# A change to a kernel

A Trainium2 kernel in Tile. Each change is traced through the code before it is run; then its result is given, and at the end why.

## The inputs

From the reference program:

~~~python
D_MODEL = 1024
BATCH = 1
SEQ = 1024
DEPTH = 1
DEC_BATCH = 8
DEC_SEQ = 1
PAST_LEN = 256
PAGE_SIZE = 128
HEAD_DIM = 64
HPG = 4
GROUPS = ((128, 1), (512, 4), (2048, 16))
N_HEADS = len(GROUPS) * HPG
ATTN_W = N_HEADS * HEAD_DIM
ATTN_OUT_W = HPG * HEAD_DIM
D_CONV = D_MODEL
CONV_K = 31
D_FF = int(math.ceil(8 * D_MODEL / 3 / 256)) * 256
D_PLE = 256
N_BUCKETS = 32
MAX_DIST = 2048
BLK = 128
EPS = 1e-6
NEG = -1e30
SCALE = HEAD_DIM ** -0.5
IN_SPLITS = (ATTN_W, 2 * ATTN_W, 3 * ATTN_W, 3 * ATTN_W + 2 * D_CONV)
IN_W = 3 * ATTN_W + 2 * D_CONV + 2 * D_MODEL
kernel_name = 'hybrid_dilated_attn_conformer_conv_decoder_step'
_drawn_inputs = setup_inputs
def setup_inputs(seed: int = 0) -> dict:
    key = jax.random.key(seed)
    ks = jax.random.split(key, 32)
    f32 = jnp.float32
    def nrm(k, shape, scale):
        return scale * jax.random.normal(k, shape, f32)
    def gain(k, shape):
        return 1.0 + 0.05 * jax.random.normal(k, shape, f32)
    cl = [min(w, PAST_LEN) for (w, _) in GROUPS]
    return {
        'x_prompt': nrm(ks[0], (BATCH, SEQ, D_MODEL), 1.0),
        'x_sample': nrm(ks[1], (DEC_BATCH, DEC_SEQ, D_MODEL), 1.0),
        'p_prompt': nrm(ks[2], (DEPTH, BATCH, SEQ, D_PLE), 1.0),
        'p_sample': nrm(ks[3], (DEPTH, DEC_BATCH, DEC_SEQ, D_PLE), 1.0),
        'cache_kv_w128': nrm(ks[4], (DEPTH, DEC_BATCH, cl[0], 2, HPG, HEAD_DIM), 1.0),
        'cache_kv_w512': nrm(ks[5], (DEPTH, DEC_BATCH, cl[1], 2, HPG, HEAD_DIM), 1.0),
        'cache_kv_w2048': nrm(ks[6], (DEPTH, DEC_BATCH, cl[2], 2, HPG, HEAD_DIM), 1.0),
        'state_conv': nrm(ks[7], (DEPTH, DEC_BATCH, CONV_K - 1, D_CONV), 0.5),
        'rel_bias': nrm(ks[8], (N_BUCKETS, N_HEADS), 0.5),
        'norm_mix_pre': gain(ks[9], (DEPTH, D_MODEL)),
        'w_in': nrm(ks[10], (DEPTH, D_MODEL, IN_W), D_MODEL ** -0.5),
        'conv_w': nrm(ks[11], (DEPTH, CONV_K, D_CONV), CONV_K ** -0.5),
        'conv_b': nrm(ks[12], (DEPTH, D_CONV), 0.02),
        'conv_ln_g': gain(ks[13], (DEPTH, D_CONV)),
        'conv_ln_b': nrm(ks[14], (DEPTH, D_CONV), 0.02),
        'w_conv_out': nrm(ks[15], (DEPTH, D_CONV, D_MODEL), D_CONV ** -0.5),
        'w_attn_out': nrm(ks[16], (DEPTH, ATTN_OUT_W, D_MODEL), ATTN_OUT_W ** -0.5),
        'w_out': nrm(ks[17], (DEPTH, D_MODEL, D_MODEL), D_MODEL ** -0.5),
        'norm_mix_post': gain(ks[18], (DEPTH, D_MODEL)),
        'norm_ffn_pre': gain(ks[19], (DEPTH, D_MODEL)),
        'w_ffn_in': nrm(ks[20], (DEPTH, D_MODEL, 2 * D_FF), D_MODEL ** -0.5),
        'w_ffn_out': nrm(ks[21], (DEPTH, D_FF, D_MODEL), D_FF ** -0.5),
        'norm_ffn_post': gain(ks[22], (DEPTH, D_MODEL)),
        'ple_norm': gain(ks[23], (DEPTH, D_MODEL)),
        'w_ple_gate': nrm(ks[24], (DEPTH, D_MODEL, D_MODEL), D_MODEL ** -0.5),
        'w_ple_proj': nrm(ks[25], (DEPTH, D_PLE, D_MODEL), D_PLE ** -0.5),
    }
def setup_inputs(seed=0):
    import zlib
    import numpy as np
    out = dict(_drawn_inputs(seed))
    spreads = {}
    factors = {'conv_ln_b': 3.47, 'ple_norm': 23.245}
    for name, (base, spread) in spreads.items():
        noise = np.random.default_rng([zlib.crc32(name.encode()), seed]).standard_normal(out[name].shape)
        drawn = base * np.exp(spread * noise) if base else spread * noise
        out[name] = jnp.asarray(drawn.astype(out[name].dtype))
    for name, factor in factors.items():
        out[name] = (out[name] * factor).astype(out[name].dtype)
    return out
~~~

## The kernel

This version passes the check below. Parts that the changes do not touch are left out, as marked.

~~~python
from collections import deque
from contextlib import ExitStack
import numpy as np
import concourse.bass as bass
import concourse.tile as tile
from concourse import mybir
from concourse._compat import with_exitstack
from concourse.masks import make_identity
F32 = mybir.dt.float32
F32R = mybir.dt.float32r
AF = mybir.ActivationFunctionType
ALU = mybir.AluOpType
AX = mybir.AxisListType
P = 128
S = 1024
NS = 8
T = S + NS
D = 1024
KT = D // P
DFF = 2816
EPS = 1e-6
NEG = -1e30
GROUPS = ((128, 1), (512, 4), (2048, 16))
CH = ((0, 384), (384, 384), (768, 264))
CW = 384
SLOT = 1056
NSLOT = 33
NRAW = 3
NSPL = 4
HID = (2, 4, 4, 4, 4, 4)
@with_exitstack
def decoder_step(ctx: ExitStack, tc: tile.TileContext, ins, outs):
    nc = tc.nc
    PSUM = bass.MemoryType.PSUM
    def pool(name, bufs, space=None):
        if space is None:
            return ctx.enter_context(tc.tile_pool(name=name, bufs=bufs))
        return ctx.enter_context(tc.tile_pool(name=name, bufs=bufs, space=space))
    const = pool("const", 1)
    actp = pool("actp", NSLOT)
    rawp = pool("rawp", NRAW)
    splp = pool("splp", NSPL)
    scp = pool("scp", 6)
    rlp = pool("rlp", 4)
    colp = pool("colp", 4)
    dram = pool("dram", 1, bass.MemoryType.DRAM)
    psg = pool("psg", 3, PSUM)
    psa = pool("psa", 1, PSUM)
    uid = [0]
    def nm(s):
        uid[0] += 1
        return f"{s}_{uid[0]}"
    def act(s, dt=F32):
        return actp.tile([P, SLOT], dt, tag="act", name=nm(s))
    def sc(s, shape=(P, 512)):
        return scp.tile(list(shape), F32, tag="sc", name=nm(s))
    def rl(s):
        return rlp.tile([P, CW], F32, tag="rl", name=nm(s))
    def bank():
        return psg.tile([P, 512], F32, tag="g", name=nm("g"))
    ALLM = ["m", "S0", "S1", "PT", "O"]
    mtags = deque(ALLM)
    def misc():
        nonlocal mtags
        mtags.rotate(-1)
        return psa.tile([P, 512], F32, tag=mtags[-1], name=nm("m"))
    V, A, G, TE, SY = nc.vector, nc.scalar, nc.gpsimd, nc.tensor, nc.sync
# ... lines 68 to 70 left out
    w_in, w_conv_out, w_out = ins["w_in"], ins["w_conv_out"], ins["w_out"]
# ... lines 72 to 76 left out
    def scratch(name, shape):
        return dram.tile(list(shape), F32, name=name)
# ... lines 79 to 82 left out
    d_x1 = scratch("d_x1", (KT, P, T))
# ... lines 84 to 86 left out
    ident = const.tile([P, P], F32, name="ident")
    make_identity(nc, ident)
    ones1 = const.tile([P, 1], F32, name="ones1")
    V.memset(ones1, 1.0)
    onesD = const.tile([P, P], F32, name="onesD")
    V.memset(onesD, 1.0 / D)
    mhalf = const.tile([P, 4], F32, name="mhalf")
    V.memset(mhalf, -0.5)
    ysp = const.tile([P, KT, NS], F32, name="ysp")
    taps = const.tile([P, KT, 31], F32, name="taps")
    vecs = const.tile([P, 8, KT], F32, name="vecs")
    NMs = [const.tile([P, 32], F32, name=f"nm{g}") for g in range(3)]
    Ls = [const.tile([P, 32], F32, name=f"l{g}") for g in range(3)]
    osm = const.tile([P, 2, NS], F32, name="osm")
    cc = const.tile([P, 44], F32, name="cc")
    (V_MIXPRE, V_CONVB, V_LNG, V_LNB, V_MIXPOST, V_FFNPRE, V_FFNPOST, V_PLE) = range(8)
    wq = []
    wt = {}
    w_emitted = [0, 0]
    def w_cols(w, c0, nk=KT):
        wq.append((w[c0 // P], nk))
        return len(wq) - 1
    def w_rows(w, k):
        wq.append((w[k * P:(k + 1) * P, :].rearrange("p (f m) -> p f m", m=P), 8))
        return len(wq) - 1
    raws = {}
    def ensure(i, ahead=2):
        i = min(i, len(wq) - 1)
        while w_emitted[0] <= min(i + ahead, len(wq) - 1):
            j = w_emitted[0]
            src, n = wq[j]
            r = rawp.tile([P, 8, P], F32, tag="raw", name=nm("raw"))
            SY.dma_start(r[:, :n], src)
            raws[j] = r
            w_emitted[0] += 1
            if w_emitted[0] - w_emitted[1] >= NRAW or w_emitted[1] <= i:
                split_next(i)
        while w_emitted[1] <= i:
            split_next(i)
    def split_next(i):
        j = w_emitted[1]
        if j > i or j not in raws:
            return
        r = raws.pop(j)
        n = wq[j][1]
        sp = splp.tile([P, 2, 8, P], F32R, tag="spl", name=nm("spl"))
        A.activation(sp[:, 0, :n], r[:, :n], AF.Copy)
        V.tensor_sub(sp[:, 1, :n], r[:, :n], sp[:, 0, :n].bitcast(F32))
        wt[j] = sp
        w_emitted[1] += 1
    def W(i):
        return wt[i]
    bg = deque()
    def pump(n):
        while n > 0 and bg:
            try:
                next(bg[0])
                n -= 1
            except StopIteration:
                bg.popleft()
    def drain_bg():
        pump(10 ** 9)
    def mm3(ps, n, hi_w, lo_w, xh, xl, first, last):
        TE.matmul(ps, hi_w, xh, start=first, stop=False)
        TE.matmul(ps, hi_w, xl, start=False, stop=False)
        TE.matmul(ps, lo_w, xh, start=False, stop=last)
    def gemm_bank(wi, xs, c, nk=KT):
        t0, n = CH[c]
        ps = bank()
        sp = W(wi)
        for k in range(nk):
            xh, xl = xs[k]
            mm3(ps[:, :n], n, sp[:, 0, k], sp[:, 1, k],
                xh[:, t0:t0 + n], xl[:, t0:t0 + n], k == 0, k == nk - 1)
        return ps
    def gemm_bank_rows(wis, f, xs, c):
        t0, n = CH[c]
        ps = bank()
        nk = len(wis)
        for k in range(nk):
            xh, xl = xs[k]
            sp = W(wis[k])
            mm3(ps[:, :n], n, sp[:, 0, f], sp[:, 1, f],
                xh[:, t0:t0 + n], xl[:, t0:t0 + n], k == 0, k == nk - 1)
        return ps
    def split_to(src, hi, lo, c):
        t0, n = CH[c]
        A.activation(hi[:, t0:t0 + n], src, AF.Copy)
        V.tensor_sub(lo[:, t0:t0 + n], src, hi[:, t0:t0 + n].bitcast(F32))
    def tok_blocks(c):
        n = CH[c][1]
        return [(b, b * P, min(P, n - b * P)) for b in range((n + P - 1) // P)]
    def token_rstd(acc, c):
        ps = misc()
        for b, o, n in tok_blocks(c):
            TE.transpose(ps[:n, o:o + P], acc[:, o:o + n], ident)
        cs = colp.tile([P, 3], F32, tag="col", name=nm("cs"))
        pv = ps[:, :CW].rearrange("p (b f) -> p b f", f=P)
        if c == 2:
            V.memset(cs, 1.0)
            V.tensor_reduce(cs[:, :2], pv[:, :2], axis=AX.X, op=ALU.add)
            V.tensor_reduce(cs[:NS, 2:3], pv[:NS, 2:3], axis=AX.X, op=ALU.add)
        else:
            V.tensor_reduce(cs, pv, axis=AX.X, op=ALU.add)
        r0 = colp.tile([P, 3], F32, tag="col", name=nm("r0"))
        V.tensor_scalar(r0, cs, 1.0 / D, EPS, op0=ALU.mult, op1=ALU.add)
        r1 = colp.tile([P, 3], F32, tag="col", name=nm("r1"))
        G.tensor_tensor(r1, r0, mhalf[:, :3], op=ALU.pow)
        return r1
    def bcast_cols(r1, c):
        rb = misc()
        for b, o, n in tok_blocks(c):
            TE.matmul(rb[:, o:o + n], r1[:n, b:b + 1].to_broadcast([n, P]), ident[:n, :n],
                      start=True, stop=True)
        return rb
    class SumSq:
        def __init__(self, c, slot=False):
            self.n, self.acc = CH[c][1], [None, None]
            self.pair = act("acc") if slot else None
        def add(self, f, src):
            n, e = self.n, f % 2
            if self.acc[e] is None:
                self.acc[e] = rl("acc") if self.pair is None else self.pair[:, e * CW:(e + 1) * CW]
                A.activation(self.acc[e][:, :n], src, AF.Square)
                return
            sq = sc("sq")
            A.activation(sq[:, :n], src, AF.Square)
            (G if e else V).tensor_add(self.acc[e][:, :n], self.acc[e][:, :n], sq[:, :n])
        def total(self):
            n = self.n
            V.tensor_add(self.acc[0][:, :n], self.acc[0][:, :n], self.acc[1][:, :n])
            return self.acc[0]
    def split_alt(src, hi, lo, c, f):
        t0, n = CH[c]
        A.activation(hi[:, t0:t0 + n], src, AF.Copy)
        (G if f % 2 else V).tensor_sub(lo[:, t0:t0 + n], src, hi[:, t0:t0 + n].bitcast(F32))
    def chunk_slots(name):
        sl = [act(name) for _ in range(4)]
        return sl, [sl[f // 2][:, f % 2 * CW:(f % 2 + 1) * CW] for f in range(KT)]
    def load_chunk(sl, src, c):
        t0, n = CH[c]
        for i, s in enumerate(sl):
            SY.dma_start(s[:, :2 * CW].rearrange("p (f t) -> p f t", t=CW)[:, :, :n],
                         src[2 * i:2 * i + 2, :, t0:t0 + n].rearrange("f p t -> p f t"))
    wi_pp = [w_rows(w_ple_proj, k) for k in range(2)]
    U0 = 2304
    wi_gate, wi_a, wi_qkv = {}, {}, {}
    triples = [(g, hp) for g in range(3) for hp in range(2)]
    for i in range(KT):
        wi_gate[i] = w_cols(w_in, U0 + D + i * P)
        wi_a[i] = w_cols(w_in, U0 + i * P)
        if i < 6:
            g, hp = triples[i]
            for j in range(3):
                wi_qkv[i, j] = w_cols(w_in, j * 768 + g * 256 + hp * P)
    wi_gB = [w_cols(w_in, U0 + 3 * D + i * P) for i in range(KT)]
    wi_gA = [w_cols(w_in, U0 + 2 * D + i * P) for i in range(KT)]
    wi_A = [w_rows(w_attn_out, k) for k in range(2)]
    wi_C = [w_cols(w_conv_out, i * P) for i in range(KT)]
    wi_O = [w_cols(w_out, i * P) for i in range(KT)]
    wi_ff = []
    h0 = 0
    for G_ in HID:
        gu = []
        for j in range(0, G_, 2):
            gu.append([(w_cols(w_ffn_in, (h0 + j + e) * P), w_cols(w_ffn_in, DFF + (h0 + j + e) * P))
                       for e in range(2)])
        wi_ff.append((gu, [w_rows(w_ffn_out, h0 + j) for j in range(G_)]))
        h0 += G_
    wi_P = [w_cols(w_ple_gate, i * P) for i in range(KT)]
    pin = [act("pT") for _ in range(2)]
    for k in range(2):
        SY.dma_start(pin[k][:, :T], pT_in[k])
    ensure(1, 0)
    SY.dma_start(vecs, ins["vecs"])
    def vec(v, f):
        return vecs[:, v, f:f + 1]
    xin = {}
    def load_x(c):
        xin[c] = chunk_slots("xin")
        load_chunk(xin[c][0], xT_in, c)
    load_x(0)
    ensure(2, 0)
    load_x(1)
    SY.dma_start(cc, ins["cc"])
    SY.dma_start(taps, ins["taps"])
    pTs = [(act("pTh", F32R), act("pTl", F32R)) for _ in range(2)]
    for c in range(3):
        t0, n = CH[c]
        for k in range(2):
            split_alt(pin[k][:, t0:t0 + n], pTs[k][0], pTs[k][1], c, k)
    hs = [(act("hh", F32R), act("hl", F32R)) for _ in range(KT)]
    def first_norm():
        for c in range(3):
            n = CH[c][1]
            xs = xin[c][1]
            sq = SumSq(c)
            for f in range(KT):
                sq.add(f, xs[f][:, :n])
# ... lines 286 to 303 left out
        t0, n = CH[c]
# ... lines 305 to 314 left out
    def setup():
# ... lines 316 to 338 left out
        tab = colp.tile([33, 12], F32, tag="tab", name="tab", bufs=1)
# ... lines 340 to 371 left out
        for half in range(2):
# ... lines 373 to 375 left out
            for s8 in range(8):
                s = half * 8 + s8
                g = (0,) * 8 + (1,) * 4 + (2, 0, 1, 2)
                TE.matmul(ps[:, s8 * 4:s8 * 4 + 4], oh[:33, s8 * P:(s8 + 1) * P],
                          tab[:, g[s] * 4:g[s] * 4 + 4], start=True, stop=True)
            V.tensor_copy(sbias[:, half * 32:(half + 1) * 32], ps[:, :32])
            yield
    biases = []
    sbias = const.tile([P, 64], F32, name="sbias")
    ys = [None] * KT
    ysum = [None]
    def conv(ct, z, t38):
        ya = act("y")
        yb = act("yb")
        V.tensor_scalar(ya[:, :S], z[:, 0:S], taps[:, ct, 0:1], vec(V_CONVB, ct), op0=ALU.mult, op1=ALU.add)
        yield
        V.tensor_scalar(yb[:, :S], z[:, 1:1 + S], taps[:, ct, 1:2], None, op0=ALU.mult)
        yield
        for j in range(2, 31):
            y = yb if j % 2 else ya
            V.scalar_tensor_tensor(y[:, :S], z[:, j:j + S], taps[:, ct, j:j + 1], y[:, :S],
                                   op0=ALU.mult, op1=ALU.add)
            yield
        V.tensor_add(ya[:, :S], ya[:, :S], yb[:, :S])
        V.scalar_tensor_tensor(ya[:, S:T], t38[:, 30:38], taps[:, ct, 30:31], ysp[:, ct],
                               op0=ALU.mult, op1=ALU.add)
        ys[ct] = ya
        if ct == 1:
            ysum[0] = act("ysum")
            G.tensor_add(ysum[0][:, :T], ys[0][:, :T], ya[:, :T])
        elif ct > 1:
            G.tensor_add(ysum[0][:, :T], ysum[0][:, :T], ya[:, :T])
        yield
    def pos_views(dst, src, g, t0, n):
        npr = min(n, S - t0)
        if g == 0:
            yield dst[:, t0:t0 + npr], src[:, :npr]
        elif g == 1:
            l0, nl = t0 // 4, npr // 4
            yield (dst[:, :S].rearrange("p (r l) -> p l r", r=4)[:, l0:l0 + nl, :],
                   src[:, :npr].rearrange("p (l r) -> p l r", r=4))
        else:
            l0, nl = t0 // 16, npr // 16
            dv = dst[:, :S].rearrange("p (j r i l) -> p l j i r", j=2, r=4, i=2)
            sv = src[:, :npr].rearrange("p (l j i r) -> p l j i r", j=2, i=2, r=4)
            for i in range(2):
                yield dv[:, l0:l0 + nl, :, i, :], sv[:, :, :, i, :]
        if npr < n:
            yield dst[:, S:T], src[:, npr:n]
    def stat_col(g, blk, head):
        if g == 0:
            return blk * 4 + head
        if g == 1:
            return (blk % 2) * 16 + head * 4 + blk // 2
        return (blk // 4) * 16 + head * 4 + blk % 4
    def o_view(o, g, blk):
        if g == 0:
            return o[:, blk * P:(blk + 1) * P]
        if g == 1:
            r, half = blk // 2, blk % 2
            return o[:, :S].rearrange("p (l r) -> p r l", r=4)[:, r, half * P:(half + 1) * P]
        j, r = blk // 4, blk % 4
        return o[:, :S].rearrange("p (l j i r) -> p j r i l", j=2, i=2, r=4)[:, j, r]
    def attn_steps(g, hp, qT, kT, vtok, oT, release):
        for blk in range(8):
# ... lines 441 to 443 left out
            def qk(blk=blk, prev=prev, ko=ko, st=st):
                k0 = (blk - 1) * P if prev else blk * P
                nk = 256 - ko
                sp = [psa.tile([P, 512], F32, tag=f"S{h}", name=nm("S")) for h in range(2)]
# ... lines 448 to 464 left out
            def pt(prev=prev, st=st):
                ps = psa.tile([P, 512], F32, tag="PT", name=nm("PT"))
# ... lines 467 to 478 left out
            def pv(blk=blk, prev=prev, st=st):
                ps = psa.tile([P, 512], F32, tag="O", name=nm("O"))
# ... lines 481 to 494 left out
    flight = deque()
    def attn_slot():
        new = steps.popleft() if steps else None
        if len(flight) > 1 and flight[1] is not None:
            flight[1][2]()
        if len(flight) > 1:
            flight.pop()
        if new is not None:
            new[0]()
        if flight and flight[0] is not None:
            flight[0][1]()
        flight.appendleft(new)
    def attn_busy():
        return bool(steps) or any(f is not None for f in flight)
    def qkv_out(i, j, src, dstT):
        g, hp = triples[i]
        ps = misc()
# ... lines 512 to 522 left out
    def kv_prompt_out(g, hp, dst, srcT):
        d = dst[g][hp]
        if g == 0:
            SY.dma_start(d, srcT[:, S - P:S])
        elif g == 1:
            SY.dma_start(d.rearrange("p (r l) -> p r l", r=4),
                         srcT[:, :S].rearrange("p (r l) -> p r l", r=4)[:, :, P:])
        else:
            SY.dma_start(d, srcT[:, :S])
    def to_tok(srcT, name):
        tok = act(name)
        for b0 in range(0, 8, 4):
            ps = misc()
            for e in range(4):
                TE.transpose(ps[:, e * P:(e + 1) * P], srcT[:, (b0 + e) * P:(b0 + e + 1) * P], ident)
            V.tensor_copy(tok[:, b0 * P:(b0 + 4) * P], ps)
        return tok
    held = {}
    def triple_bank(i, j, c):
        g, hp = triples[i]
        t0, n = CH[c]
        if c == 0:
            held[j] = act("qkv"[j] + "T")
        ps = gemm_bank(wi_qkv[i, j], hs, c)
        for dst, src in pos_views(held[j], ps, g, t0, n):
            A.activation(dst, src, AF.Copy, scale=0.125 if j == 0 else 1.0)
    def triple_done(i):
        g, hp = triples[i]
        qT, kT, vT = held[0], held[1], held[2]
        for j in range(3):
            qkv_out(i, j, None, held[j])
        vtok = to_tok(vT, "vtok")
        kv_prompt_out(g, hp, vTo, vT)
        kv_prompt_out(g, hp, kTo, kT)
        oT = act("oT")
        attn_steps(g, hp, qT, kT, vtok, oT, None)
    ohl = []
    def sample_attention():
        qkv = act("sq")
        SY.dma_start(qkv[:, :768], d_qkv[:, 0, :])
        score = colp.tile([P, 16, 4], F32, tag="score", name="score", bufs=1)
# ... lines 564 to 567 left out
        def load_kv(qi, t):
            kt = act("skv")
            kv = kt[:, :1024].rearrange("p (s f) -> p s f", s=4)
            if qi < 2:
                SY.dma_start(kv, c0[:, qi * 4:(qi + 1) * 4, t, :])
            elif qi == 2:
                SY.dma_start(kv, c1[:, :, 0, t, :])
            else:
                SY.dma_start(kv[:, 0], c2[:, 0, t, :])
                SY.dma_start(kt[:, 256:1024], d_qkv[:, 1 + t, :])
            return kt, kv
        def qv(g):
            return qkv[:, g * 256:(g + 1) * 256].rearrange("p (s f) -> p s f", s=1)
# ... lines 581 to 595 left out
        mx = colp.tile([P, 4], F32, tag="smx", name="smx", bufs=1)
        V.tensor_reduce(mx, score.rearrange("p s h -> p h s"), axis=AX.X, op=ALU.max)
        ps = misc()
        TE.transpose(ps[:4, :P], mx, ident)
        m4 = colp.tile([4, NS], F32, tag="m4", name="m4", bufs=1)
        V.tensor_reduce(m4, ps[:4, :P].rearrange("h (b k) -> h b k", k=16), axis=AX.X, op=ALU.max)
        m4x = colp.tile([4, NS, 16], F32, tag="m4x", name="m4x", bufs=1)
        V.tensor_copy(m4x, m4.rearrange("h (b o) -> h b o", o=1).to_broadcast([4, NS, 16]))
        ps = misc()
        TE.transpose(ps[:, :4], m4x.rearrange("h b k -> h (b k)"), ident[:4, :4])
        yield
        mb = colp.tile([P, 1, 4], F32, tag="mb", name="mb", bufs=1)
# ... lines 608 to 610 left out
        l4 = colp.tile([P, 4], F32, tag="l4", name="l4", bufs=1)
# ... lines 612 to 627 left out
        ps = misc()
# ... lines 629 to 633 left out
        rd = colp.tile([P, 16], F32, tag="srd", name="srd", bufs=1)
# ... lines 635 to 637 left out
    def combine():
# ... lines 639 to 643 left out
        for which, src in ((0, NMs), (1, Ls)):
# ... lines 645 to 667 left out
            if which == 0:
                M = act("cM")
# ... lines 670 to 687 left out
        fv = M[:16, 256:1024]
# ... lines 689 to 691 left out
        for hp in range(2):
# ... lines 693 to 712 left out
            V.tensor_copy(o3[0][:, S:T], osm[:, hp])
            hi, lo = act("oh", F32R), act("ol", F32R)
            A.activation(hi[:, :T], o3[0][:, :T], AF.Copy)
            V.tensor_sub(lo[:, :T], o3[0][:, :T], hi[:, :T].bitcast(F32))
            ohl.append((hi, lo))
            yield
    bg.append(setup())
    mtags = deque(["m"])
    for i in range(KT):
        sig = []
        for c in range(3):
            ensure(wi_gate[i] + (2 if c else 1))
            t0, n = CH[c]
            ps = gemm_bank(wi_gate[i], hs, c)
            s = rl("sg")
            A.activation(s[:, :n], ps[:, :n], AF.Sigmoid)
            sig.append(s)
            if i >= 6:
                attn_slot()
            pump(3)
        z = act("z")
        G.memset(z[:, :30], 0.0)
        t38 = colp.tile([P, 38], F32, tag="t38", name=nm("t38"), bufs=3)
        for c in range(3):
            ensure(wi_a[i] + 2)
            t0, n = CH[c]
            ps = gemm_bank(wi_a[i], hs, c)
            npr = min(n, S - t0)
            V.tensor_mul(z[:, 30 + t0:30 + t0 + npr], ps[:, :npr], sig[c][:, :npr])
            if c == 2:
                V.tensor_mul(t38, ps[:, 226:264], sig[c][:, 226:264])
            attn_slot()
            pump(2)
        ps = misc()
        TE.transpose(ps[:38, :P], t38, ident)
        r = sc("zrow", (38, P))
        V.tensor_copy(r, ps[:38, :P])
        SY.dma_start(cvp[:, i * P:(i + 1) * P], r[:30, :])
        SY.dma_start(cvs[:, 29, i * P:(i + 1) * P], r[30:38, :])
        bg.append(conv(i, z, t38))
        if i < 6:
            for j in range(3):
                for c in range(3):
                    ensure(wi_qkv[i, j] + 2)
                    triple_bank(i, j, c)
                    attn_slot()
                    pump(3)
            while attn_busy():
                attn_slot()
            triple_done(i)
        if i == 5:
            bg.append(sample_attention())
    while attn_busy():
        attn_slot()
    def layer_norm():
        for c in range(3):
            t0, n = CH[c]
            mb = misc()
            TE.matmul(mb[:, :n], onesD, ysum[0][:, t0:t0 + n], start=True, stop=True)
            sq = SumSq(c)
            for f in range(KT):
                yv = ys[f][:, t0:t0 + n]
                V.tensor_sub(yv, yv, mb[:, :n])
                sq.add(f, yv)
                if f % 2:
                    yield
            r1 = token_rstd(sq.total(), c)
            yield
            rb = bcast_cols(r1, c)
            for f in range(KT):
                yv = ys[f][:, t0:t0 + n]
                V.scalar_tensor_tensor(yv, yv, vec(V_LNG, f), rb[:, :n], op0=ALU.mult, op1=ALU.mult)
                s = sc("sw")
                A.activation(s[:, :n], yv, AF.Sigmoid, bias=vec(V_LNB, f))
                V.scalar_tensor_tensor(yv, yv, vec(V_LNB, f), s[:, :n], op0=ALU.add, op1=ALU.mult)
                yield
    bg.append(combine())
    bg.append(layer_norm())
    for wis, dst in ((wi_gB, d_gB), (wi_gA, d_gA)):
        for i in range(KT):
            for c in range(3):
                ensure(wis[i] + 2)
                t0, n = CH[c]
                ps = gemm_bank(wis[i], hs, c)
                s = rl("sg")
                A.activation(s[:, :n], ps[:, :n], AF.Sigmoid)
                SY.dma_start(dst[i, :, t0:t0 + n], s[:, :n])
                pump(4)
    drain_bg()
    ss = [(act("sh", F32R), act("sl", F32R)) for _ in range(KT)]
    def swish():
        for c in range(3):
            t0, n = CH[c]
            for f in range(KT):
                split_alt(ys[f][:, t0:t0 + n], ss[f][0], ss[f][1], c, f)
                yield
    bg.append(swish())
    ensure(wi_A[1])
    for c in range(3):
        t0, n = CH[c]
        for f in range(KT):
            ga = rl("ga")
            SY.dma_start(ga[:, :n], d_gA[f, :, t0:t0 + n])
            ps = gemm_bank_rows(wi_A, f, ohl, c)
            o = sc("mA")
            V.tensor_mul(o[:, :n], ps[:, :n], ga[:, :n])
            SY.dma_start(d_mA[f, :, t0:t0 + n], o[:, :n])
            pump(1)
    drain_bg()
    def blocks(wis, fn, per=4):
        for b0 in range(0, len(wis), per):
            blk = wis[b0:b0 + per]
            for c in range(3):
                for e, wi in enumerate(blk):
                    if c == 0:
                        ensure(wi, 2)
                    fn(b0 + e, wi, c)
                    if c == 2:
                        ensure(blk[0] + per + e, 2)
    mixs = [(act("mh", F32R), act("ml", F32R)) for _ in range(KT)]
    def c_bank(f, wi, c):
        t0, n = CH[c]
        gb, ma = rl("gb"), rl("ma")
        SY.dma_start(gb[:, :n], d_gB[f, :, t0:t0 + n])
        SY.dma_start(ma[:, :n], d_mA[f, :, t0:t0 + n])
        ps = gemm_bank(wi, ss, c)
        V.tensor_mul(gb[:, :n], ps[:, :n], gb[:, :n])
        V.tensor_add(gb[:, :n], gb[:, :n], ma[:, :n])
        split_to(gb[:, :n], mixs[f][0], mixs[f][1], c)
    blocks(wi_C, c_bank)
    chains = []
    def tick():
        for ch in list(chains):
            ch[1] -= 1
            if ch[1] <= 0:
                try:
                    ch[1] = next(ch[0])
                except StopIteration:
                    chains.remove(ch)
    def norm_chain(c, ms, sq, v_post, d_res, v_pre, dsts, d_save):
        t0, n = CH[c]
        sl, res = chunk_slots("res")
        load_chunk(sl, d_res, c)
        yield 1
        r1 = token_rstd(sq.total(), c)
        yield 1
        rb = bcast_cols(r1, c)
        sq2 = SumSq(c, True)
        for f in range(KT):
            mv = ms[f][:, t0:t0 + n]
            V.scalar_tensor_tensor(mv, mv, vec(v_post, f), rb[:, :n], op0=ALU.mult, op1=ALU.mult)
            V.tensor_add(mv, mv, res[f][:, :n])
            sq2.add(f, mv)
            if d_save is not None:
                SY.dma_start(d_save[f, :, t0:t0 + n], mv)
            if f % 4 == 3:
                yield 1
        r1 = token_rstd(sq2.total(), c)
        yield 1
        rb = bcast_cols(r1, c)
        for f in range(KT):
            hf = sc("hf")
            V.scalar_tensor_tensor(hf[:, :n], ms[f][:, t0:t0 + n], vec(v_pre, f), rb[:, :n],
                                   op0=ALU.mult, op1=ALU.mult)
            split_alt(hf[:, :n], dsts[f][0], dsts[f][1], c, f)
            if f % 4 == 3:
                yield 1
    ms = [act("mo") for _ in range(KT)]
    accs = [None] * 3
    def o_bank(f, wi, c):
        t0, n = CH[c]
        if f == 0:
            accs[c] = SumSq(c, True)
        ps = gemm_bank(wi, mixs, c)
        A.activation(ms[f][:, t0:t0 + n], ps[:, :n], AF.Copy)
        accs[c].add(f, ms[f][:, t0:t0 + n])
        tick()
        if f == KT - 1:
            chains.append([norm_chain(c, ms, accs[c], V_MIXPOST, xT_in, V_FFNPRE, mixs, d_x1), 0])
    blocks(wi_O, o_bank)
    h2 = mixs
    def cache_copies():
        for g in range(3):
            Lg = caches[g].shape[1]
            for b in range(NS):
                SY.dma_start(kvs[g][b, :Lg - 1].rearrange("s t h d -> s (t h d)"),
                             caches[g][b, 1:].rearrange("s t h d -> s (t h d)"))
                yield 4
        for b in range(NS):
            SY.dma_start(cvs[b, :29, :], state[b, 1:, :])
            yield 4
    chains.append([cache_copies(), 40])
    hid = [(act("uh", F32R), act("ul", F32R)) for _ in range(4)]
    fac = [act("fa") for _ in range(KT)]
    for gi, (gu, wo) in enumerate(wi_ff):
        nh = len(wo)
        for pi, pairs in enumerate(gu):
            nxt = gu[pi + 1][0][0] if pi + 1 < len(gu) else wo[0]
            for c in range(3):
                t0, n = CH[c]
                for e, (wg, wu) in enumerate(pairs):
                    if c == 0:
                        ensure(wg, 2)
                    ps = gemm_bank(wg, h2, c)
                    tick()
                    s = rl("sl")
                    A.activation(s[:, :n], ps[:, :n], AF.Silu)
                    if c == 0:
                        ensure(wu, 2)
                    if c == 2:
                        ensure(nxt + 2 * e, 2)
                    ps = gemm_bank(wu, h2, c)
                    tick()
                    V.tensor_mul(s[:, :n], ps[:, :n], s[:, :n])
                    hh, hl = hid[pi * 2 + e]
                    split_to(s[:, :n], hh, hl, c)
                    if c == 2:
                        ensure(nxt + 2 * e + 1, 2)
        last = gi == len(wi_ff) - 1
        for c in range(3):
            t0, n = CH[c]
            for f in range(KT):
                if c == 0 and f == 0:
                    ensure(wo[-1], 2)
                ps = gemm_bank_rows(wo, f, hid[:nh], c)
                fv = fac[f][:, t0:t0 + n]
                if gi == 0:
                    V.tensor_copy(fv, ps[:, :n])
                else:
                    V.tensor_add(fv, fv, ps[:, :n])
                if last:
                    if f == 0:
                        accs[c] = SumSq(c, True)
                    accs[c].add(f, fv)
                    if f % 2:
                        tick()
                    if f == KT - 1:
                        chains.append([norm_chain(c, fac, accs[c], V_FFNPOST, d_x1, V_PLE, h2, None), 0])
    def p_bank(f, wi, c):
        t0, n = CH[c]
        pp = rl("ppr")
        SY.dma_start(pp[:, :n], d_pp[f, :, t0:t0 + n])
        ps = gemm_bank(wi, h2, c)
        tick()
        g = sc("pg")
        A.activation(g[:, :n], ps[:, :n], AF.Sigmoid)
        V.tensor_mul(g[:, :n], g[:, :n], pp[:, :n])
        yv = fac[f][:, t0:t0 + n]
        V.tensor_add(yv, yv, g[:, :n])
        SY.dma_start(yT[f, :, t0:t0 + n], yv)
    blocks(wi_P, p_bank)
def _t5_bucket(dist):
    n_b, max_d = 32, 2048
    dist = np.asarray(dist).astype(np.int32)
    ex = n_b // 2
    d = np.maximum(dist, 1).astype(np.float32)
    large = ex + np.floor(np.log(d / ex) / np.log(max_d / ex) * (n_b - ex)).astype(np.int32)
    large = np.minimum(large, n_b - 1)
    return np.where(dist < ex, dist, large).astype(np.int32)
def _constants():
    oh = np.zeros((32, 3, 130), np.float32)
    for g, (win, dil) in enumerate(GROUPS):
        for i in range(129):
            oh[int(_t5_bucket((128 - i) * dil)), g, i] = 1.0
# ... lines 977 to 1002 left out
_INS = ['x_prompt', 'x_sample', 'p_prompt', 'p_sample', 'cache_kv_w128', 'cache_kv_w512', 'cache_kv_w2048',
# ... lines 1004 to 1006 left out
_TILED = ('w_in', 'w_conv_out', 'w_out', 'w_ffn_in', 'w_ple_gate')
_VECS = ('norm_mix_pre', 'conv_b', 'conv_ln_g', 'conv_ln_b', 'norm_mix_post', 'norm_ffn_pre',
         'norm_ffn_post', 'ple_norm')
_OUTS = {'yT': (KT, P, T), 'kT0': (2, P, 128), 'kT1': (2, P, 512), 'kT2': (2, P, 1024),
# ... lines 1011 to 1029 left out
def _rows(k, v, g):
    n = k.shape[2]
    r = np.stack([k.reshape(256, n).T, v.reshape(256, n).T], 1)
    if g == 1:
        r = r.reshape(4, n // 4, 2, 256).swapaxes(0, 1)
    elif g == 2:
        r = r.reshape(2, 4, 2, n // 16, 2, 256).transpose(3, 0, 2, 1, 4, 5)
    return np.ascontiguousarray(r).reshape(1, 1, n, 2, 4, 64)
def kernel(**inputs):
    import concourse.bacc as _bacc
    import concourse.tile as _tile
    from concourse.bass_utils import run_bass_kernel_spmd as _run
    nc = _bacc.Bacc("TRN2", target_bir_lowering=False, num_devices=1)
    laid = _lay_out({n: np.asarray(inputs[n]) for n in _INS})
    arrays, ins, outs = {}, {}, {}
    for name, a in laid.items():
        arrays[f"in_{name}_dram"] = a
        ins[name] = nc.dram_tensor(f"in_{name}_dram", a.shape, mybir.dt.from_np(a.dtype), kind="ExternalInput").ap()
    for name, shape in _OUTS.items():
        outs[name] = nc.dram_tensor(f"out_{name}_dram", shape, F32, kind="ExternalOutput").ap()
    for n in ('kT', 'vT', 'kvs'):
        outs[n] = [outs[f"{n}{g}"] for g in range(3)]
    with _tile.TileContext(nc, schedule_with_timeline_sim=True) as tc:
        decoder_step(tc, ins, outs)
    res = _run(nc, [arrays], core_ids=[0]).results[0]
    o = {n: np.asarray(res[f"out_{n}_dram"]) for n in _OUTS}
    y = np.ascontiguousarray(o['yT'].reshape(D, T).T)
    kvp = [_rows(o[f'kT{g}'], o[f'vT{g}'], g) for g in range(3)]
    return (y[:S].reshape(1, S, D), y[S:].reshape(NS, 1, D), *kvp, o['cvp'].reshape(1, 1, 30, D),
            *(o[f'kvs{g}'][None] for g in range(3)), o['cvs'][None])
~~~

## The check

Each version is built for the chip and then run in the instruction-level simulator with its race detector on. The run must end, and the outputs must be finite and agree with the reference within bounds. A version can fail by a data race, a semaphore race, a deadlock, NaN or inf, wrong values, a read of memory that it has not written, or a refusal by the build. The simulator fills memory that was never written with NaN and refuses most reads of bytes that still belong to an earlier tile. Tile gives a tile its slot at its first write; tiles of one tag take their slots in the order in which the code first writes them, while other ready work may be reordered; a deadlock over slots is found when the kernel is built.

## Change 1, to the kernel above

~~~diff
--- before.py
+++ after.py
@@ -24,10 +24,12 @@
 CH = ((0, 384), (384, 384), (768, 264))
 CW = 384
 SLOT = 1056
-NSLOT = 33
+NSLOT = 42
 NRAW = 3
-NSPL = 4
-HID = (2, 4, 4, 4, 4, 4)
+LOW = 0
+BUD = 2.6
+CYCLES = [("u", 0), ("u", 1)] + [x for i in range(6) for x in (("t", i), ("u", i + 2))]
+HID = (4, 4, 4, 4, 4, 2)
 @with_exitstack
 def decoder_step(ctx: ExitStack, tc: tile.TileContext, ins, outs):
     nc = tc.nc
@@ -39,8 +41,7 @@
     const = pool("const", 1)
     actp = pool("actp", NSLOT)
     rawp = pool("rawp", NRAW)
-    splp = pool("splp", NSPL)
-    scp = pool("scp", 6)
+    scp = pool("scp", 5)
     rlp = pool("rlp", 4)
     colp = pool("colp", 4)
     dram = pool("dram", 1, bass.MemoryType.DRAM)
@@ -110,40 +111,34 @@
         wq.append((w[k * P:(k + 1) * P, :].rearrange("p (f m) -> p f m", m=P), 8))
         return len(wq) - 1
     raws = {}
-    def ensure(i, ahead=2):
+    def ensure(i):
         i = min(i, len(wq) - 1)
-        while w_emitted[0] <= min(i + ahead, len(wq) - 1):
-            j = w_emitted[0]
-            src, n = wq[j]
-            r = rawp.tile([P, 8, P], F32, tag="raw", name=nm("raw"))
-            SY.dma_start(r[:, :n], src)
-            raws[j] = r
-            w_emitted[0] += 1
-            if w_emitted[0] - w_emitted[1] >= NRAW or w_emitted[1] <= i:
-                split_next(i)
         while w_emitted[1] <= i:
-            split_next(i)
-    def split_next(i):
-        j = w_emitted[1]
-        if j > i or j not in raws:
-            return
-        r = raws.pop(j)
-        n = wq[j][1]
-        sp = splp.tile([P, 2, 8, P], F32R, tag="spl", name=nm("spl"))
-        A.activation(sp[:, 0, :n], r[:, :n], AF.Copy)
-        V.tensor_sub(sp[:, 1, :n], r[:, :n], sp[:, 0, :n].bitcast(F32))
-        wt[j] = sp
-        w_emitted[1] += 1
+            while w_emitted[0] < min(w_emitted[1] + NRAW, len(wq)):
+                j = w_emitted[0]
+                src, n = wq[j]
+                r = rawp.tile([P, 8 * P], F32, tag="raw", name=nm("raw"))
+                SY.dma_start(r[:, :n * P].rearrange("p (k m) -> p k m", m=P), src)
+                raws[j] = r
+                w_emitted[0] += 1
+            j = w_emitted[1]
+            r, n = raws.pop(j), wq[j][1]
+            hi, lo = act("wh", F32R), act("wl", F32R)
+            A.activation(hi[:, :n * P], r[:, :n * P], AF.Copy)
+            V.tensor_sub(lo[:, :n * P], r[:, :n * P], hi[:, :n * P].bitcast(F32))
+            wt[j] = tuple(x[:, :n * P].rearrange("p (k m) -> p k m", m=P) for x in (hi, lo))
+            w_emitted[1] += 1
     def W(i):
         return wt[i]
     bg = deque()
-    def pump(n):
-        while n > 0 and bg:
+    def pump(us):
+        tc.cur_priority += LOW
+        while us > 0 and bg:
             try:
-                next(bg[0])
-                n -= 1
+                us -= next(bg[0]) or 1.0
             except StopIteration:
                 bg.popleft()
+        tc.cur_priority -= LOW
     def drain_bg():
         pump(10 ** 9)
     def mm3(ps, n, hi_w, lo_w, xh, xl, first, last):
@@ -156,7 +151,7 @@
         sp = W(wi)
         for k in range(nk):
             xh, xl = xs[k]
-            mm3(ps[:, :n], n, sp[:, 0, k], sp[:, 1, k],
+            mm3(ps[:, :n], n, sp[0][:, k], sp[1][:, k],
                 xh[:, t0:t0 + n], xl[:, t0:t0 + n], k == 0, k == nk - 1)
         return ps
     def gemm_bank_rows(wis, f, xs, c):
@@ -166,7 +161,7 @@
         for k in range(nk):
             xh, xl = xs[k]
             sp = W(wis[k])
-            mm3(ps[:, :n], n, sp[:, 0, f], sp[:, 1, f],
+            mm3(ps[:, :n], n, sp[0][:, f], sp[1][:, f],
                 xh[:, t0:t0 + n], xl[:, t0:t0 + n], k == 0, k == nk - 1)
         return ps
     def split_to(src, hi, lo, c):
@@ -232,10 +227,11 @@
     U0 = 2304
     wi_gate, wi_a, wi_qkv = {}, {}, {}
     triples = [(g, hp) for g in range(3) for hp in range(2)]
-    for i in range(KT):
-        wi_gate[i] = w_cols(w_in, U0 + D + i * P)
-        wi_a[i] = w_cols(w_in, U0 + i * P)
-        if i < 6:
+    for kind, i in CYCLES:
+        if kind == "u":
+            wi_gate[i] = w_cols(w_in, U0 + D + i * P)
+            wi_a[i] = w_cols(w_in, U0 + i * P)
+        else:
             g, hp = triples[i]
             for j in range(3):
                 wi_qkv[i, j] = w_cols(w_in, j * 768 + g * 256 + hp * P)
@@ -257,7 +253,7 @@
     pin = [act("pT") for _ in range(2)]
     for k in range(2):
         SY.dma_start(pin[k][:, :T], pT_in[k])
-    ensure(1, 0)
+    ensure(1)
     SY.dma_start(vecs, ins["vecs"])
     def vec(v, f):
         return vecs[:, v, f:f + 1]
@@ -266,7 +262,7 @@
         xin[c] = chunk_slots("xin")
         load_chunk(xin[c][0], xT_in, c)
     load_x(0)
-    ensure(2, 0)
+    ensure(2)
     load_x(1)
     SY.dma_start(cc, ins["cc"])
     SY.dma_start(taps, ins["taps"])
@@ -388,14 +384,14 @@
         ya = act("y")
         yb = act("yb")
         V.tensor_scalar(ya[:, :S], z[:, 0:S], taps[:, ct, 0:1], vec(V_CONVB, ct), op0=ALU.mult, op1=ALU.add)
-        yield
+        yield 0.7
         V.tensor_scalar(yb[:, :S], z[:, 1:1 + S], taps[:, ct, 1:2], None, op0=ALU.mult)
-        yield
+        yield 0.7
         for j in range(2, 31):
             y = yb if j % 2 else ya
             V.scalar_tensor_tensor(y[:, :S], z[:, j:j + S], taps[:, ct, j:j + 1], y[:, :S],
                                    op0=ALU.mult, op1=ALU.add)
-            yield
+            yield 1.2
         V.tensor_add(ya[:, :S], ya[:, :S], yb[:, :S])
         V.scalar_tensor_tensor(ya[:, S:T], t38[:, 30:38], taps[:, ct, 30:31], ysp[:, ct],
                                op0=ALU.mult, op1=ALU.add)
@@ -405,7 +401,7 @@
             G.tensor_add(ysum[0][:, :T], ys[0][:, :T], ya[:, :T])
         elif ct > 1:
             G.tensor_add(ysum[0][:, :T], ysum[0][:, :T], ya[:, :T])
-        yield
+        yield 1.3
     def pos_views(dst, src, g, t0, n):
         npr = min(n, S - t0)
         if g == 0:
@@ -718,23 +714,21 @@
             yield
     bg.append(setup())
     mtags = deque(["m"])
-    for i in range(KT):
+    def u_pair(i):
         sig = []
         for c in range(3):
-            ensure(wi_gate[i] + (2 if c else 1))
+            ensure(wi_gate[i] + 1)
             t0, n = CH[c]
             ps = gemm_bank(wi_gate[i], hs, c)
             s = rl("sg")
             A.activation(s[:, :n], ps[:, :n], AF.Sigmoid)
             sig.append(s)
-            if i >= 6:
-                attn_slot()
-            pump(3)
+            pump(BUD)
         z = act("z")
         G.memset(z[:, :30], 0.0)
-        t38 = colp.tile([P, 38], F32, tag="t38", name=nm("t38"), bufs=3)
+        t38 = colp.tile([P, 38], F32, tag="t38", name=nm("t38"), bufs=4)
         for c in range(3):
-            ensure(wi_a[i] + 2)
+            ensure(wi_a[i] + 1)
             t0, n = CH[c]
             ps = gemm_bank(wi_a[i], hs, c)
             npr = min(n, S - t0)
@@ -742,7 +736,7 @@
             if c == 2:
                 V.tensor_mul(t38, ps[:, 226:264], sig[c][:, 226:264])
             attn_slot()
-            pump(2)
+            pump(BUD)
         ps = misc()
         TE.transpose(ps[:38, :P], t38, ident)
         r = sc("zrow", (38, P))
@@ -750,18 +744,20 @@
         SY.dma_start(cvp[:, i * P:(i + 1) * P], r[:30, :])
         SY.dma_start(cvs[:, 29, i * P:(i + 1) * P], r[30:38, :])
         bg.append(conv(i, z, t38))
-        if i < 6:
-            for j in range(3):
-                for c in range(3):
-                    ensure(wi_qkv[i, j] + 2)
-                    triple_bank(i, j, c)
-                    attn_slot()
-                    pump(3)
-            while attn_busy():
+    def triple(i):
+        for j in range(3):
+            for c in range(3):
+                ensure(wi_qkv[i, j] + 1)
+                triple_bank(i, j, c)
                 attn_slot()
-            triple_done(i)
+                pump(BUD)
+        while attn_busy():
+            attn_slot()
+        triple_done(i)
         if i == 5:
             bg.append(sample_attention())
+    for kind, i in CYCLES:
+        (u_pair if kind == "u" else triple)(i)
     while attn_busy():
         attn_slot()
     def layer_norm():
@@ -791,13 +787,13 @@
     for wis, dst in ((wi_gB, d_gB), (wi_gA, d_gA)):
         for i in range(KT):
             for c in range(3):
-                ensure(wis[i] + 2)
+                ensure(wis[i] + 1)
                 t0, n = CH[c]
                 ps = gemm_bank(wis[i], hs, c)
                 s = rl("sg")
                 A.activation(s[:, :n], ps[:, :n], AF.Sigmoid)
                 SY.dma_start(dst[i, :, t0:t0 + n], s[:, :n])
-                pump(4)
+                pump(BUD)
     drain_bg()
     ss = [(act("sh", F32R), act("sl", F32R)) for _ in range(KT)]
     def swish():
@@ -819,16 +815,16 @@
             SY.dma_start(d_mA[f, :, t0:t0 + n], o[:, :n])
             pump(1)
     drain_bg()
-    def blocks(wis, fn, per=4):
+    def blocks(wis, fn, per):
         for b0 in range(0, len(wis), per):
             blk = wis[b0:b0 + per]
             for c in range(3):
                 for e, wi in enumerate(blk):
                     if c == 0:
-                        ensure(wi, 2)
+                        ensure(wi + (1 if e + 1 < per else 0))
                     fn(b0 + e, wi, c)
                     if c == 2:
-                        ensure(blk[0] + per + e, 2)
+                        ensure(blk[-1] + 1 + min(e, 3))
     mixs = [(act("mh", F32R), act("ml", F32R)) for _ in range(KT)]
     def c_bank(f, wi, c):
         t0, n = CH[c]
@@ -839,7 +835,7 @@
         V.tensor_mul(gb[:, :n], ps[:, :n], gb[:, :n])
         V.tensor_add(gb[:, :n], gb[:, :n], ma[:, :n])
         split_to(gb[:, :n], mixs[f][0], mixs[f][1], c)
-    blocks(wi_C, c_bank)
+    blocks(wi_C, c_bank, 4)
     chains = []
     def tick():
         for ch in list(chains):
@@ -851,17 +847,19 @@
                     chains.remove(ch)
     def norm_chain(c, ms, sq, v_post, d_res, v_pre, dsts, d_save):
         t0, n = CH[c]
-        sl, res = chunk_slots("res")
-        load_chunk(sl, d_res, c)
         yield 1
         r1 = token_rstd(sq.total(), c)
         yield 1
         rb = bcast_cols(r1, c)
-        sq2 = SumSq(c, True)
+        sq2 = SumSq(c)
         for f in range(KT):
             mv = ms[f][:, t0:t0 + n]
+            if f % 2 == 0:
+                res = act("res")
+                SY.dma_start(res[:, :2 * CW].rearrange("p (f t) -> p f t", t=CW)[:, :, :n],
+                             d_res[f:f + 2, :, t0:t0 + n].rearrange("f p t -> p f t"))
             V.scalar_tensor_tensor(mv, mv, vec(v_post, f), rb[:, :n], op0=ALU.mult, op1=ALU.mult)
-            V.tensor_add(mv, mv, res[f][:, :n])
+            V.tensor_add(mv, mv, res[:, f % 2 * CW:f % 2 * CW + n])
             sq2.add(f, mv)
             if d_save is not None:
                 SY.dma_start(d_save[f, :, t0:t0 + n], mv)
@@ -882,14 +880,14 @@
     def o_bank(f, wi, c):
         t0, n = CH[c]
         if f == 0:
-            accs[c] = SumSq(c, True)
+            accs[c] = SumSq(c)
         ps = gemm_bank(wi, mixs, c)
         A.activation(ms[f][:, t0:t0 + n], ps[:, :n], AF.Copy)
         accs[c].add(f, ms[f][:, t0:t0 + n])
         tick()
         if f == KT - 1:
             chains.append([norm_chain(c, ms, accs[c], V_MIXPOST, xT_in, V_FFNPRE, mixs, d_x1), 0])
-    blocks(wi_O, o_bank)
+    blocks(wi_O, o_bank, 8)
     h2 = mixs
     def cache_copies():
         for g in range(3):
@@ -904,50 +902,55 @@
     chains.append([cache_copies(), 40])
     hid = [(act("uh", F32R), act("ul", F32R)) for _ in range(4)]
     fac = [act("fa") for _ in range(KT)]
-    for gi, (gu, wo) in enumerate(wi_ff):
-        nh = len(wo)
+    def gu_pair(pi, e, wg, wu, c):
+        t0, n = CH[c]
+        ps = gemm_bank(wg, h2, c)
+        tick()
+        s = sc("sl")
+        A.activation(s[:, :n], ps[:, :n], AF.Silu)
+        ps = gemm_bank(wu, h2, c)
+        tick()
+        V.tensor_mul(s[:, :n], ps[:, :n], s[:, :n])
+        hh, hl = hid[pi * 2 + e]
+        split_to(s[:, :n], hh, hl, c)
+    def ffn_out(gi, wo, f, c):
+        t0, n = CH[c]
+        ps = gemm_bank_rows(wo, f, hid[:len(wo)], c)
+        fv = fac[f][:, t0:t0 + n]
+        if gi == 0:
+            V.tensor_copy(fv, ps[:, :n])
+        else:
+            V.tensor_add(fv, fv, ps[:, :n])
+        if f % 2:
+            tick()
+    for gi, (gu, wo) in enumerate(wi_ff[:-1]):
         for pi, pairs in enumerate(gu):
             nxt = gu[pi + 1][0][0] if pi + 1 < len(gu) else wo[0]
             for c in range(3):
-                t0, n = CH[c]
                 for e, (wg, wu) in enumerate(pairs):
                     if c == 0:
-                        ensure(wg, 2)
-                    ps = gemm_bank(wg, h2, c)
-                    tick()
-                    s = rl("sl")
-                    A.activation(s[:, :n], ps[:, :n], AF.Silu)
-                    if c == 0:
-                        ensure(wu, 2)
+                        ensure(wu + (1 if e == 0 else 0))
+                    gu_pair(pi, e, wg, wu, c)
                     if c == 2:
-                        ensure(nxt + 2 * e, 2)
-                    ps = gemm_bank(wu, h2, c)
-                    tick()
-                    V.tensor_mul(s[:, :n], ps[:, :n], s[:, :n])
-                    hh, hl = hid[pi * 2 + e]
-                    split_to(s[:, :n], hh, hl, c)
-                    if c == 2:
-                        ensure(nxt + 2 * e + 1, 2)
-        last = gi == len(wi_ff) - 1
+                        ensure(nxt + 2 * e + 1)
+        ensure(wo[-1])
         for c in range(3):
+            for f in range(KT):
+                ffn_out(gi, wo, f, c)
+        ensure(wo[-1] + 3)
+    gu, wo = wi_ff[-1]
+    gi = len(wi_ff) - 1
+    for c in range(3):
+        for e, (wg, wu) in enumerate(gu[0]):
+            ensure(wu + 1)
+            gu_pair(0, e, wg, wu, c)
+        ensure(wo[-1])
+        accs[c] = SumSq(c)
+        for f in range(KT):
+            ffn_out(gi, wo, f, c)
             t0, n = CH[c]
-            for f in range(KT):
-                if c == 0 and f == 0:
-                    ensure(wo[-1], 2)
-                ps = gemm_bank_rows(wo, f, hid[:nh], c)
-                fv = fac[f][:, t0:t0 + n]
-                if gi == 0:
-                    V.tensor_copy(fv, ps[:, :n])
-                else:
-                    V.tensor_add(fv, fv, ps[:, :n])
-                if last:
-                    if f == 0:
-                        accs[c] = SumSq(c, True)
-                    accs[c].add(f, fv)
-                    if f % 2:
-                        tick()
-                    if f == KT - 1:
-                        chains.append([norm_chain(c, fac, accs[c], V_FFNPOST, d_x1, V_PLE, h2, None), 0])
+            accs[c].add(f, fac[f][:, t0:t0 + n])
+        chains.append([norm_chain(c, fac, accs[c], V_FFNPOST, d_x1, V_PLE, h2, None), 0])
     def p_bank(f, wi, c):
         t0, n = CH[c]
         pp = rl("ppr")
@@ -960,7 +963,7 @@
         yv = fac[f][:, t0:t0 + n]
         V.tensor_add(yv, yv, g[:, :n])
         SY.dma_start(yT[f, :, t0:t0 + n], yv)
-    blocks(wi_P, p_bank)
+    blocks(wi_P, p_bank, 8)
 def _t5_bucket(dist):
     n_b, max_d = 32, 2048
     dist = np.asarray(dist).astype(np.int32)
@@ -1049,7 +1052,7 @@
         outs[name] = nc.dram_tensor(f"out_{name}_dram", shape, F32, kind="ExternalOutput").ap()
     for n in ('kT', 'vT', 'kvs'):
         outs[n] = [outs[f"{n}{g}"] for g in range(3)]
-    with _tile.TileContext(nc, schedule_with_timeline_sim=True) as tc:
+    with _tile.TileContext(nc) as tc:
         decoder_step(tc, ins, outs)
     res = _run(nc, [arrays], core_ids=[0]).results[0]
     o = {n: np.asarray(res[f"out_{n}_dram"]) for n in _OUTS}
~~~

### Trace

1. The diff in order.
   - Constants: `NSLOT` 33→42; `NSPL` goes; `LOW`, `BUD`, `CYCLES` are new; `HID` becomes (4,4,4,4,4,2).
   - Pools: `splp` is removed; `scp` 6→5.
   - `ensure`: split weights become two "act" tiles, hi and lo; raw tiles are flat. The gemms index `sp[0][:, k]`.
   - `pump` counts microseconds; `conv` yields costs.
   - Main loop: `u_pair` and `triple` in `CYCLES` order; `t38` bufs 3→4.
   - `blocks` takes `per` 4 or 8, with new prefetch indices.
   - `norm_chain`: `SumSq(c)` in "rl", `res` loaded in pairs.
   - FFN: `gu_pair`, `ffn_out`, last group chunk-major; `s` moves from "rl" to "sc".
   - `TileContext` loses an argument.

2. Does SBUF still hold it? Per partition, padded to 32 B:
   - const: 512+32+512+32+256+992+256+384+384+64+192+256 = 3,872.
   - actp: 42×4,224 = 177,408; rawp: 12,288; scp: 10,240; rlp: 6,144.
   - printed colp: col 128, t38 640, tab 64, score 256, smx 32, m4 32, m4x 512, mb 32, l4 32, srd 64 = 1,792.
   
   The sum is 211,744. The Trainium skill's SBUF page gives about 208 KiB usable, which leaves about 1,200 for any unseen colp tags. Such tags could only be in left-out lines, so a refusal stays open but unproven. PSUM is unchanged at 3+5 banks.

3. Weight layout. `hi[:, :n * P]` covers at most 1,024 of 1,056 columns. `"p (k m) -> p k m"` puts block k at k·128, as the old `sp[:, 0, k]` did. A wi_pp or wi_A row tile uses n=8 and index f. The low part is still r minus the rounded high part, on V, from SBUF. Every column read was written.

4. Raw tiles. `while w_emitted[0] < min(w_emitted[1] + NRAW, len(wq))`: on the first call raws 0,1,2 load, then weight 0 splits. Raw 3 takes slot 0, whose two readers were just issued. Three live raws fit three slots.

5. Are weights emitted before use under the new order? `wq` follows `CYCLES` (u0,u1,t0,u2,…,t5,u7), the same list that drives execution. `ensure(wi_gate[i] + 1)` reaches wi_a[i]; `ensure(wi_qkv[i, j] + 1)` reaches the next entry. All eight u and six t occur once. `min(i, len(wq) - 1)` bounds the end.

6. Background pace. Three 1.2 steps consume 2.6, so a conv of 32 yields takes about 11 pumps. A t/u cycle has 9+6=15. After u0 and u1 two convs may wait, plus setup; the backlog then shrinks. Pending convs hold t38 tiles, and four buffers fit roughly three pending plus a new one. `setup` precedes conv0 in FIFO order; 21 pumps run before triple_done(0), against 14 pumps before, though of 2 or 3 steps each. The setup yield count is not printed.

7. Act slots at startup: pins 2, pp weights 4, gate weight 2, xin 8, pTs 4. When hs (16) is written the pins are dead: 34. A further four for chunk 2 makes 38. This fits 42 even before xin[0] dies.

8. Act slots at t5, j=1: hs 16, oT4 1, `biases[2]` 1, t4's q/k/vtok 3, new q/k 2, ys0–5 6, ysum 1, conv6 3 = 33, plus two weights, 4: 37. At j=2 vT arrives, but t4's q and k had their last qk at the fifth slot: 32+4.

9. Act slots at u7's gate loop, where attention is no longer stepped: hs 16, `biases[2]` 1, t5's q/k/vtok 3, ys0–6 7, ysum 1, weights 4 = 32. Could `sample_attention` fill the remainder, while oT5, later in code order, waits behind it? Its `sq` makes 33, and each `skv` one more. Five sample tiles at once would still fit beside `sq`. In the passing order, i=6, hs 16, `biases[2]` 1, q/k/vtok 3, ys 6 and ysum 1 made 27 of 33, so six places existed for the first sample step. Five steps now precede attention, but there are ten places. Lines 581–595 are not printed; no overrun follows from what is.

10. gB/gA phase: hs 16, ys 8, ysum 1, weights 4 = 29, leaving thirteen for combine, against eight of 33 before. `drain_bg()` finishes whatever 2.6 per bank leaves undone, before `swish` reads ys.

11. C blocks: ss 16 + mixs 16 + four weights 8 = 40. At c==2 the load `blk[-1] + 1 + min(e, 3)` follows the last use of weight e, so four stay live.

12. O block with per=8: mixs 16 + ms 8 + eight weights 16 = 40, and one `res` makes 41. During c==2 weight e retires before its successor loads. Each `res` tile dies after its odd f, so one is live in code order.

13. Does the chain overwrite `mixs` too early? It is appended at f==7 of chunk c, after every gemm on that chunk. Its next() calls are: wait, rstd, two halves, rstd, two halves, stop: eight. Eight ticks per chunk finish chunk 0 in c=1 and chunk 1 in c=2. Chunk 2 gets 4+4 ticks from `gu_pair` at c=0 and c=1, before c=2 reads it.

14. "rl", four slots. At o_bank c=1: accs[0] 2, then accs[1] at f=0 and f=1 make exactly four. Tick 2, after f=1's add, closes accs[0] through `token_rstd`; tick 3 opens sq2's two. Still four. In p_bank accs[2] or sq2 is two and `pp` one: three. `gu_pair`'s s is in "sc", alongside one sq or hf across a tick, so five suffices there. The attention use of "sc" is not printed.

15. FFN act count: h2 16, hid 8, fac 8, four weights 8 = 40. During the first group ms 8 stands where fac will, plus one res; ms ends at c=1, before any `ffn_out`. `ensure(wo[-1] + 3)` loads three after wo is dead.
   
   Last group: HID 2 gives gu 4 and wo 2, all needed in each c: 12. Only hid[0:2] lives, 4; total 16+4+8+12 = 40, res 41. HID sums to 22 = 2816/128, so no column is lost.

16. Last-group chains: chunk c writes h2[c] only after its gu gemms. Ticks in c+1: four from gu_pair, four from odd f: eight. Chunk 2 completes in p_bank's c=0 pass. P: 16+8+16 = 40, as `res` is gone before the eighth weight is split.

17. res addressing: pair f,f+1 loads into halves 0 and CW; `res[:, f % 2 * CW:f % 2 * CW + n]` reads only loaded bytes. d_x1 is a Tile DRAM tile, so its reload is ordered after the save. Single `m` bank: each chain ends before the next takes its misc.

18. `tc.cur_priority` with LOW=0 leaves priority numerically unchanged; the default scheduler is builder behaviour with no printed fault.

19. Weighing: no printed line yields a race, stale read or wrong index. The riskiest access is the weight tile sharing tag "act", peaking at 41 of 42; closed by retirements at c==2 and by one `res` per pair. What remains open is a full SBUF and the hidden slot use in sample_attention. The forecast is a pass.

Verdict before the run: it passes the check (chance of passing: 73 in 100).

### Result

The version passed the check.

## Why change 1 passed

A near version deadlocked:

~~~text
DeadlockException: Deadlock detected!
Tile res_2048_15256 (needed by I-15257, InstDMACopy from kernel.py::859) is waiting for a slot of tag 'act' of pool 'actp' (bufs=42); all of that tag's slots are held by fa_1490_9447, fa_1491_9448, fa_1492_9449, fa_1493_9450, fa_1494_9451, fa_1495_9452, fa_1496_9453, fa_1497_9454, mh_1218_7581, mh_1220_7583, mh_1222_7585, mh_1224_7587, mh_1226_7589, mh_1228_7591, mh_1230_7593, mh_1232_7595, ml_1219_7582, ml_1221_7584, ml_1223_7586, ml_1225_7588, ml_1227_7590, ml_1229_7592, ml_1231_7594, ml_1233_7596, uh_1482_9439, uh_1484_9441, ul_1483_9440, ul_1485_9442, wh_1997_14925, wh_2000_14931, wh_2003_ [cut]
[cut]
~~~

From that version to this one:

~~~diff
--- before.py
+++ after.py
@@ -28,5 +28,5 @@
 NRAW = 3
 LOW = 0
-BUD = 3.2
+BUD = 2.6
 CYCLES = [("u", 0), ("u", 1)] + [x for i in range(6) for x in (("t", i), ("u", i + 2))]
 HID = (4, 4, 4, 4, 4, 2)
@@ -945,5 +945,5 @@
             ensure(wu + 1)
             gu_pair(0, e, wg, wu, c)
-        ensure(wo[-1] + 1)
+        ensure(wo[-1])
         accs[c] = SumSq(c)
         for f in range(KT):
~~~

The place that failed is the last FFN group, which like the O block reaches 41 of the 42 slots of tag "act". In each of the three chunks `gu_pair` and `ffn_out` need all six weights: four gate/up and two `wo`, or 12 tiles. With `h2` 16, `fac` 8 and two hid pairs 4, that is 40. The previous chunk's `norm_chain` adds one `res`: 41. `ensure(wo[-1])` keeps it there by stopping before the first `wi_P` weight.

The near version's `ensure(wo[-1] + 1)` also split that weight, two more tiles. The message lists `fa` 8, `mh` and `ml` 16, `uh` and `ul` 4, which is 28; the code gives 14 weight tiles, although the list is cut. That makes 42, and `res` waits.

The wait likely closes into a cycle this way: the chain's `sq` and `hf` depend on `res` and come before later `sl` tiles of tag "sc", so the gemms that would retire gate/up weights stop behind them. The extra weight is read only in `p_bank`, which reads the `h2` that the chain writes.

The slot rule comes from the message, the counts from the code. The `BUD` hunk does not enter this count. The deadlock was found while building, so nothing reached a chip.

The trace in hindsight. The forecast was right. Step 15 decided it: "total 16+4+8+12 = 40, res 41", the very margin that the near version used up. Step 19 credits "retirements at c==2" for the peak; in the last group the six weights stay live across chunks, and `ensure(wo[-1])` is what holds the count.

Step 6 is false at "against 14 pumps before": the old order ran 3 + 3 + 9 = 15 before `triple_done(0)`. Nothing hangs on it.

The pass settles the doubts of steps 2 and 9, the nearly full SBUF and the slots of `sample_attention`; both rested on left-out lines, as did the setup yield count in step 6.

To carry over. When weights move into the pool that also holds activations, count the live tiles of that tag at every prefetch call, with the background chain's own tile included. Where weights are reused across chunks, a prefetch one entry further can take the chain's last slot.
